# A change to a kernel

A Trainium2 kernel in Tile. Each change is traced through the code before it is run; then its result is given, and at the end why.

## The inputs

From the reference program:

~~~python
D_MODEL = 2048
BATCH = 1
SEQ = 256
DEPTH = 2
DEC_BATCH = 8
DEC_SEQ = 1
PAST_LEN = 1024
PAGE_SIZE = 128
D_MIX = D_MODEL
EPS = 1e-6
ATT_HEAD_DIM = 64
ATT_HEADS = D_MIX // (4 * ATT_HEAD_DIM)
ATT_KV_HEADS = max(1, ATT_HEADS // 4)
ATT_GROUP = ATT_HEADS // ATT_KV_HEADS
D_ATT = ATT_HEADS * ATT_HEAD_DIM
WINDOW = 128
ROPE_THETA = 500000.0
ROPE_DIM = ATT_HEAD_DIM // 4
SSM_HEAD_DIM = 64
SSM_HEADS = D_MIX // (2 * SSM_HEAD_DIM)
D_SSM = SSM_HEADS * SSM_HEAD_DIM
SSM_GROUPS = 2
D_STATE = 128
CONV_WIDTH = 4
CONV_DIM = D_SSM + 2 * SSM_GROUPS * D_STATE
SSM_CHUNK = 128
MLSTM_HEADS = 4
MLSTM_HEAD_DIM = D_MIX // (4 * MLSTM_HEADS)
D_MLSTM = MLSTM_HEADS * MLSTM_HEAD_DIM
MLSTM_CHUNK = 128
D_FF = 4 * D_MODEL
IN_WIDTH = D_ATT + 2 * ATT_KV_HEADS * ATT_HEAD_DIM + D_SSM + CONV_DIM + SSM_HEADS + 4 * D_MLSTM + 2 * MLSTM_HEADS
kernel_name = 'hybrid_swa_ssd_mlstm_step'
~~~

The reference program's inputs, by name, type and shape:

~~~text
x_prompt: float32 [1, 256, 2048]
x_sample: float32 [8, 1, 2048]
cache_swa_k: float32 [2, 8, 128, 2, 64]
cache_swa_v: float32 [2, 8, 128, 2, 64]
state_conv: float32 [2, 8, 3, 1536]
state_ssm: float32 [2, 8, 16, 64, 128]
state_mlstm_C: float32 [2, 8, 4, 128, 128]
state_mlstm_n: float32 [2, 8, 4, 128]
state_mlstm_m: float32 [2, 8, 4]
w_norm_mix: float32 [2, 2048]
w_in: float32 [2, 2048, 5400]
attn_sinks: float32 [2, 2, 4]
conv_w: float32 [2, 4, 1536]
conv_b: float32 [2, 1536]
dt_bias: float32 [2, 16]
a_log: float32 [2, 16]
d_skip: float32 [2, 16]
w_norm_ssm: float32 [2, 1024]
igate_b: float32 [2, 4]
fgate_b: float32 [2, 4]
w_norm_mlstm: float32 [2, 512]
w_out: float32 [2, 2048, 2048]
w_norm_mlp: float32 [2, 2048]
w_up: float32 [2, 2048, 8192]
w_down: float32 [2, 8192, 2048]
w_norm_final: float32 [2048]
~~~

## The kernel

This version passes the check below. Parts that the changes do not touch are left out, as marked.

~~~python
from contextlib import ExitStack
import numpy as np
import concourse.bass as bass
from concourse import mybir
from concourse._compat import with_exitstack
F32 = mybir.dt.float32
F32R = mybir.dt.float32r
BF16 = mybir.dt.bfloat16
I32 = mybir.dt.int32
AF = mybir.ActivationFunctionType
ALU = mybir.AluOpType
AX = mybir.AxisListType
PSUM = bass.MemoryType.PSUM
L = 2
P = 128
T = 264
NS = 8
# ... lines 18 to 23 left out
C_ID, C_COS, C_SIN, C_SEL, C_MLO, C_MUP, C_SS, C_SV, C_SK, C_N = 0, 128, 392, 656, 720, 848, 976, 984, 992, 1000
BUDGET = 1.7
class Half:
    def __init__(self, src, rhs, first, last, done, need=()):
        self.src, self.rhs, self.first, self.last, self.done, self.need = src, rhs, first, last, done, need
@with_exitstack
def trunk(ctx, tc, I, O):
    nc = tc.nc
    vec, act, pool, pe = nc.vector, nc.scalar, nc.gpsimd, nc.tensor
    tt, stt, ts = vec.tensor_tensor, vec.scalar_tensor_tensor, vec.tensor_scalar
    ptt = pool.tensor_tensor
    A = act.activation
    MUL, ADD, SUB, MAX, MIN = ALU.mult, ALU.add, ALU.subtract, ALU.max, ALU.min
    cp = ctx.enter_context(tc.tile_pool(name="cp", bufs=1))
# ... lines 38 to 40 left out
    def st(shape, tag, dt=F32, bufs=1):
        return sp.tile(list(shape), dt, name=tag, tag=tag, bufs=bufs)
    def acc_tile():
        return ps.tile([P, T], F32, name="acc", tag="acc", bufs=2)
    def sg_tile(shape):
        return ps.tile(shape, F32, name="sg", tag="sg", bufs=2)
    def ms_tile(shape):
        return ps.tile(shape, F32, name="ms", tag="ms", bufs=4)
    def ra_tile(shape=(P, T)):
        return st(shape, "ra", bufs=3)
    def ac_tile(shape=(P, T)):
        return st(shape, "ac", bufs=3)
    def eA(shape):
        return st(shape, "eA", bufs=2)
    def eB(shape):
        return st(shape, "eB", bufs=2)
# ... lines 57 to 60 left out
    active = []
    evacs = []
    later_ = []
    def setf(name):
        flags[name] = slot[0]
    def ok(name, lag=1):
        return name in flags and slot[0] >= flags[name] + lag
    def wait(*names, lag=1):
        while not all(ok(n, lag) for n in names):
            yield 0.0
# ... lines 71 to 77 left out
    def run_tasks():
        spent = 0.0
        for g in list(active):
            try:
                spent += next(g)
            except StopIteration:
                active.remove(g)
            if spent > BUDGET:
                break
    def run_evacs():
        while evacs:
            fn, need = evacs[0]
            if not all(ok(n) for n in need):
                return
            evacs.pop(0)
# ... lines 93 to 96 left out
        run_later()
        run_tasks()
    xt = cp.tile([P, KB, T], F32, name="xt")
    cst = cp.tile([P, C_SEL], F32, name="cst")
# ... lines 101 to 107 stand in the diff
    ones = cp.tile([P, P], F32, name="ones")
    zeros = cp.tile([64, P], F32, name="zeros")
    sgn = cp.tile([P, 1], F32, name="sgn")
    pool.memset(ones, 1.0)
    warm = st((P, 1), "coef")
    A(out=warm, in_=ones[:, 0:1], func=AF.Exp)
    pool.memset(zeros, 0.0)
    pool.memset(sgn, 1.0)
    pool.memset(sgn[32:64], -1.0)
    identb = cp.tile([P, P], BF16, name="identb")
    maskb = cp.tile([P, 2, P], BF16, name="maskb")
    sel = cp.tile([P, 64], F32R, name="sel")
# ... lines 120 to 122 left out
    ssq = cp.tile([P, T], F32, name="ssq")
    rb = cp.tile([P, T], F32, name="rb")
    UU = [(uh[:, k], ul[:, k]) for k in range(KB)]
    def split(hi, lo, src):
        act.copy(out=hi, in_=src)
# ... lines 128 to 137 stand in the diff
    def square(total, src, first, eng=None):
        f = eng or ptt
        if first:
            f(out=total, in0=src, in1=src, op=MUL)
        else:
            sq = st((P, T), "sqt")
# ... lines 144 to 165 stand in the diff
        RB = "rb" + n_ + "a"
        R, S, M_ = slice(0, 64), slice(0, 32), slice(32, 64)
        lo, hi = slice(0, 64), slice(64, 128)
        t_ = {}
        def setup():
            hv = t_["hv"] = st((P, 60), "hv")
            pool.tensor_scalar(out=hv, in0=V[:, V_CW:V_CW + 60], scalar1=0.5, scalar2=None, op0=MUL)
            coef = t_["coef"] = st((P, 1), "coef")
            A(out=coef, in_=V[:, V_AL:V_AL + 1], func=AF.Exp)
# ... lines 175 to 186 stand in the diff
        def gates(acc):
            G = t_["G"] = st((P, 12, T), "m3")
            graw = G[:, 0]
            tt(out=graw, in0=acc, in1=rb, op=MUL)
            active.insert(0, gates_rows(G))
        def gates_rows(G):
# ... lines 193 to 196 left out
            ts(out=v2, in0=graw[R], scalar1=gb[R], scalar2=sgn[R], op0=ADD, op1=MUL)
            stt(out=nab, in0=v2, scalar=-1.0, in1=v2, op0=MUL, op1=MIN)
            A(out=ex, in_=nab, func=AF.Exp)
            yield 0.6
            ts(out=dn, in0=ex, scalar1=2.0, scalar2=None, op0=ADD)
# ... lines 202 to 206 left out
            ts(out=pl, in0=z2, scalar1=1.0 / 17, scalar2=None, op0=MUL)
            for d in (15, 13):
                stt(out=pl, in0=pl, scalar=1.0 / d, in1=z2, op0=ADD, op1=MUL)
            yield 1.7
            for d in (11, 9, 7, 5, 3):
                stt(out=pl, in0=pl, scalar=1.0 / d, in1=z2, op0=ADD, op1=MUL)
            yield 1.7
            stt(out=lg, in0=pl, scalar=1.0, in1=z, op0=ADD, op1=MUL)
            ts(out=rl, in0=v2, scalar1=0.0, scalar2=None, op0=MAX)
            stt(out=spl, in0=lg, scalar=2.0, in1=rl, op0=MUL, op1=ADD)
            ts(out=dA, in0=spl, scalar1=coef[R], scalar2=None, op0=MUL)
            yield 1.1
            for c in range(2):
# ... lines 220 to 225 stand in the diff
            tt(out=e, in0=itg, in1=abM, op=SUB)
            yield 1.5
            sm = st((P, 8), "sm")
# ... lines 229 to 237 left out
            A(out=emt[M_], in_=mt, func=AF.Exp, scale=-1.0)
            yield 1.5
            Ra = t_["Ra"] = st((P, 256), "Ra", F32R)
            vec.tensor_copy(out=Ra[S], in_=abS[:, 0:256])
            ts(out=Ra[M_], in0=M[:, 0:256], scalar1=-1.0, scalar2=None, op0=MUL)
            tt(out=Ra[64:96], in0=abS[:, 0:256], in1=Ra[S].bitcast(F32), op=SUB)
            stt(out=Ra[96:128], in0=M[:, 0:256], scalar=-1.0, in1=Ra[M_].bitcast(F32), op0=MUL, op1=SUB)
            Rf = G[R, 1, 0:152]
            ea = G[S, 9]
            A(out=ea, in_=abS, func=AF.Exp)
            A(out=Rf[M_, 24:152], in_=M[:, P:256], func=AF.Exp, scale=-1.0, bias=mprev)
# ... lines 249 to 264 left out
            for c in range(2):
                cs = slice(c * P, c * P + P)
                A(out=wk[:, cs], in_=abS[:, cs], func=AF.Exp, scale=-1.0, bias=abS[:, c * P + 127:c * P + 128])
                ts(out=sm[M_, 1 + c:2 + c], in0=M[:, c * P + 127:c * P + 128], scalar1=-1.0, scalar2=None, op0=MUL)
                A(out=Q[M_, 1, cs], in_=e[:, cs], func=AF.Exp, bias=sm[M_, 1 + c:2 + c])
            yield 1.5
            Rb = t_["Rb"] = st((P, 152), "Rb", F32R)
            vec.tensor_copy(out=Rb[R], in_=Rf)
            tt(out=Rb[64:128], in0=Rf, in1=Rb[R].bitcast(F32), op=SUB)
# ... lines 274 to 277 left out
            pool.tensor_scalar(out=eal[S], in0=ident[S, 0:16], scalar1=ea[:, 255:256], scalar2=None, op0=MUL)
            yield 0.9
            yield 0.0
            qps = ms_tile([P, 4, P])
            for i in range(2):
                for c in range(2):
                    pe.transpose(qps[:, i * 2 + c], Q[:, i, c * P:c * P + P], ident)
            qc = t_["qc"] = st((P, 2, P), "qc")
            q2c = t_["q2c"] = st((P, 2, P), "q2c")
            act.copy(out=qc, in_=qps[:, 0:2])
            act.copy(out=q2c, in_=qps[:, 2:4])
            EX = t_["EX"] = st((P, 8, 16), "EX")
# ... lines 290 to 296 stand in the diff
            pe.matmul(xp, lhsT=ones, rhs=eal, start=True, stop=True)
            dec = t_["dec"] = st((P, 16), "dec")
            act.copy(out=dec, in_=xp)
            for h0 in (0, 2):
                xp = ms_tile([P, 2, 152])
                for h in range(2):
                    pe.matmul(xp[:, h], lhsT=sel[:, 32 + h0 + h:33 + h0 + h].to_broadcast([P, P]), rhs=Rb, start=True, stop=True)
                act.copy(out=EG[:, h0:h0 + 2], in_=xp)
            setf("cols" + n_)
            yield 0.3
        swap = [8, 9, 10, 11, 12, 13, 14, 15, 0, 1, 2, 3, 4, 5, 6, 7] + list(range(16, 32))
        def rope(acc, dsts, fl):
            x = ra_tile()
            tt(out=x, in0=acc, in1=rb, op=MUL)
            w = ac_tile()
# ... lines 312 to 328 left out
        def att_v(acc):
# ... lines 330 to 333 left out
            def rest():
# ... lines 335 to 342 left out
                yield from wait("k" + n_)
# ... lines 344 to 361 left out
        def att_prompt():
            yield from wait(*[f"q{j}" + n_ for j in range(4)], "kv" + n_)
            qT, km, vt = t_["qT"], t_["km"], t_["vt"]
            skb = V[:, V_SKB:V_SKB + 8]
            for c in range(2):
                cs = slice(c * P, c * P + P)
# ... lines 368 to 417 left out
                ot = ms_tile([P, 4, P])
# ... lines 419 to 423 left out
        def att_sample():
            yield from wait(*[f"q{j}" + n_ for j in range(4)], "kv" + n_)
            qT, KT, VC, vnew = t_["qT"], t_["KT"], t_["VC"], t_["vnew"]
# ... lines 427 to 450 left out
            dg = st((P, 64), "adg")
# ... lines 452 to 497 left out
        def bcs(i):
            if "bc" not in t_:
                t_["bc"] = st((P, 4, 288), "bc")
            return t_["bc"][:, i]
# ... lines 502 to 505 left out
        def ssd():
            yield from wait("cols" + n_, *[f"cv{8 + i}" + n_ for i in range(4)])
            bc, qc, q2c, Ra, EX = t_["bc"], t_["qc"], t_["q2c"], t_["Ra"], t_["EX"]
            SA, SB, SC, SD = [st((P, 2112), t) for t in ("hA", "lA", "hB", "lB")]
            xdt = [SA[:, 0:1024], SA[:, 1024:2048]]
            btok = SB[:, 0:512].rearrange("p (a n) -> p a n", a=4)
            cbT = SB[:, 512:1024].rearrange("p (a n) -> p a n", a=4)
            xw0, ytok1 = SC[:, 0:1024], SC[:, 1024:2048]
            xw1, S0T = SD[:, 0:1024], SD[:, 1024:2048]
            ytok = [SB[:, 1024:2048], ytok1]
            bp = ms_tile([P, 4, P])
            for c in range(2):
                for g in range(2):
                    pe.transpose(bp[:, 2 * c + g], bc[:, g, c * P:c * P + P], ident)
            act.copy(out=btok, in_=bp)
            cb = ms_tile([P, 4, P])
            for c in range(2):
                cs = slice(c * P, c * P + P)
                for g in range(2):
                    pe.matmul(cb[:, 2 * c + g], lhsT=bc[:, g, cs], rhs=bc[:, 2 + g, cs], start=True, stop=True)
            act.copy(out=cbT, in_=cb)
            cbs = st((P, 2, NS), "cbs")
            tt(out=cbs, in0=bc[:, 0:2, 259:288:4], in1=bc[:, 2:4, 259:288:4], op=MUL)
            yield 0.1
            srow = t_["srow"] = st((P, 4, P), "srow", F32R)
            sr = ms_tile([P, 4, P])
            for i in range(4):
                pe.transpose(sr[:, i], bc[:, i, 160:288], ident)
            act.copy(out=srow, in_=sr)
            tt(out=srow[0:32], in0=sr[96:128], in1=srow[96:128].bitcast(F32), op=SUB)
            cbp = ms_tile([P, 2, NS])
            pe.matmul(cbp, lhsT=ones, rhs=cbs, start=True, stop=True)
            cbb = t_["cbb"] = st((P, 2, NS), "cbb")
            act.copy(out=cbb, in_=cbp)
            yield 0.6
            def x_tokens(jq, c):
                xs = t_["xs"]
                xp = ms_tile([P, 4, P])
                for j in range(4):
                    pe.transpose(xp[:, j], xs[:, 4 * jq + j, c * P:c * P + P], ident)
                xq = xp.rearrange("p j (s d) -> p (j s) d", d=64)
                fs = slice(512 * jq, 512 * jq + 512)
                def col(t, k):
                    return t[:, c, k + 8 * jq:k + 8 * jq + 8].unsqueeze(2).to_broadcast([P, 8, 64])
                def v3(t):
                    return t[:, fs].rearrange("p (h d) -> p h d", d=64)
                tt(out=v3(xdt[c]), in0=xq, in1=col(qc, 64), op=MUL)
                tt(out=v3((xw0, xw1)[c]), in0=xq, in1=col(qc, 96), op=MUL)
            def state(g):
                fs = slice(512 * g, 512 * g + 512)
                s0 = ms_tile([P, 512])
                pe.matmul(s0, lhsT=btok[:, g], rhs=xw0[:, fs], start=True, stop=True)
                act.copy(out=S0T[:, fs], in_=s0)
            def final_state(g):
                fs = slice(512 * g, 512 * g + 512)
                s1 = ms_tile([P, 512])
                pe.matmul(s1, lhsT=btok[:, 2 + g], rhs=xw1[:, fs], start=True, stop=True)
                so = eA([P, 512])
                ptt(out=so.rearrange("p (h d) -> p h d", d=64), in0=S0T[:, fs].rearrange("p (h d) -> p h d", d=64),
                    in1=t_["dec"][:, 8 * g:8 * g + 8].unsqueeze(2).to_broadcast([P, 8, 64]), op=MUL)
# ... lines 566 to 605 stand in the diff
                cs = slice(c * P, c * P + P)
                xs = t_["xs"]
                yp = ms_tile([P, 4, P])
                for j in range(4):
                    hb = 4 * g + j
                    pe.transpose(yp[:, j], ytok[c][:, hb * P:hb * P + P], ident)
                for j in range(4):
                    hb = 4 * g + j
                    stt(out=xs[:, hb, cs], in0=xs[:, hb, cs], scalar=D[:, hb:hb + 1], in1=yp[:, j], op0=MUL, op1=ADD)
                setf(f"y{c}{g}" + n_)
            for jq in range(2):
                yield from wait(*[f"cv{4 * jq + i}" + n_ for i in range(4)])
# ... lines 618 to 624 left out
            active.append(ssm_sample())
# ... lines 626 to 628 left out
            yield 0.0
            final_state(0)
            yield 0.0
# ... lines 632 to 648 stand in the diff
                to_channels(*back.pop(0))
                yield 1.1
            setf("y" + n_)
        def ssm_sample():
            CS = st((P, 8, NS), "CS")
            EX, dtx, srow, xs = t_["EX"], t_["dtx"], t_["srow"], t_["xs"]
            yield from wait("attp" + n_, "atts" + n_)
            S0 = {}
            def load(b):
                S0[b] = st((P, 8, P), "S0", bufs=2)
                nc.sync.dma_start(out=S0[b], in_=I["ssm"][l, b])
            load(0)
            yield 0.0
            load(1)
# ... lines 663 to 665 left out
            for b in range(NS):
                s0 = S0.pop(b)
                bp = sg_tile([P, 4, P])
                pe.matmul(bp, lhsT=ssel[:, b:b + 1].to_broadcast([P, P]), rhs=srow, start=True, stop=True)
# ... lines 670 to 686 left out
            yield from wait("y" + n_)
# ... lines 688 to 691 left out
            tt(out=ys.rearrange("p (g j) b -> p g j b", g=2), in0=dtx.rearrange("p (g j) b -> p g j b", g=2),
               in1=t_["cbb"].unsqueeze(2).to_broadcast([P, 2, 4, NS]), op=MUL)
            tt(out=ys, in0=ys, in1=t1, op=ADD)
            tt(out=t1, in0=xs[:, :, 259:288:4], in1=D.unsqueeze(2).to_broadcast([P, 8, NS]), op=MUL)
            tt(out=xs[:, :, 256:T], in0=ys, in1=t1, op=ADD)
            setf("ys" + n_)
            yield 0.6
        def m_evac(i):
            def f(acc):
# ... lines 701 to 703 left out
                if i < 4:
                    stt(out=dst, in0=acc, scalar=KSC, in1=rb, op0=MUL, op1=MUL)
                else:
                    tt(out=dst, in0=acc, in1=rb, op=MUL)
# ... lines 708 to 713 stand in the diff
            m3, q2c, qc, EG, Ra = t_["m3"], t_["q2c"], t_["qc"], t_["EG"], t_["Ra"]
            mk, mv, mq = m3[:, 0:4], m3[:, 4:8], m3[:, 8:12]
            MC = st((P, 2112), "hB")
            MD = st((P, 2112), "lB")
# ... lines 718 to 722 left out
            for c in range(2):
                cs = slice(c * P, c * P + P)
                kp = ms_tile([P, 4, P])
                for h in range(4):
                    pe.transpose(kp[:, h], mk[:, h, cs], ident)
                tt(out=kw[:, c], in0=kp, in1=q2c[:, c, 32:36].unsqueeze(2).to_broadcast([P, 4, P]), op=MUL)
                vp = ms_tile([P, 4, P])
                for h in range(4):
                    pe.transpose(vp[:, h], mv[:, h, cs], ident)
                act.copy(out=vt1[:, c, :, 0:P], in_=vp)
                yield 0.6
            kws, qgs, n0s, dsum, qk = [t_.setdefault(k, st((P, 4, NS), k)) for k in ("kws", "qgs", "n0s", "dsum", "qk")]
            nc.sync.dma_start(out=n0s, in_=I["mn"][l])
# ... lines 736 to 775 left out
            prev = None
            for c in (0, 1, 2):
                cs = slice(c * P, c * P + P)
# ... lines 779 to 797 left out
                if c < 2:
                    sg = sg_tile([P, 4, P])
# ... lines 800 to 802 left out
                    E = eA([P, 4, P])
                    for h in range(4):
                        A(out=E[:, h], in_=sg[:, h], func=AF.Exp, bias=qc[:, c, 32 + h:33 + h])
                    qkp = sg_tile([P, 4, P])
                    for h in range(4):
                        pe.matmul(qkp[:, h], lhsT=mk[:, h, cs], rhs=mq[:, h, cs], start=True, stop=True)
                    sw = eB([P, 4, P])
                    tt(out=sw, in0=qkp, in1=E, op=MUL)
# ... lines 811 to 814 left out
                if prev is not None:
                    pcs = slice(pc * P, pc * P + P)
                    stt(out=den, in0=den, scalar=-1.0, in1=den, op0=MUL, op1=MAX)
                    tt(out=den, in0=den, in1=q2c[:, pc, 64 + 32 - 32:68], op=MAX)
                    vec.reciprocal(out=r_, in_=den)
                    stt(out=v_, in0=n2, scalar=1.0 / 128, in1=r_, op0=MUL, op1=MUL)
                    tt(out=v_, in0=v_, in1=r_, op=MUL)
                    ts(out=v_, in0=v_, scalar1=EPS, scalar2=None, op0=ADD)
                    rsqrt(y_, v_, x_)
                    stt(out=x_, in0=y_, scalar=0.5, in1=r_, op0=MUL, op1=MUL)
                    hn = junk
# ... lines 826 to 831 stand in the diff
                    for h in range(4):
                        A(out=num[:, h, pcs], in_=hp[:, h], func=AF.Copy, scale=V[:, V_NML + h:V_NML + h + 1])
                    yield 0.0
                prev = nprev
            setf("mp" + n_)
        def mlstm_sample():
# ... lines 838 to 842 left out
            def load(b2):
                mCs[b2] = st((P, 2, 4, P), "S0", bufs=2)
                nc.sync.dma_start(out=mCs[b2], in_=I["mC"][l, :, 2 * b2:2 * b2 + 2])
            load(0)
            load(1)
            yield 0.0
            sums = ms_tile([P, 2, 4, NS])
            pe.matmul(sums[:, 0], lhsT=ones, rhs=qk, start=True, stop=True)
            pe.matmul(sums[:, 1], lhsT=ones, rhs=dsum, start=True, stop=True)
# ... lines 852 to 854 left out
            for b2 in range(4):
                mC = mCs.pop(b2)
                pr = tb((P, 2, 4, P))
                for i in range(2):
                    b = 2 * b2 + i
                    qb = ms_tile([P, 4, P])
                    pe.matmul(qb, lhsT=ssel[:, 8 + b:9 + b].to_broadcast([P, P]), rhs=row, start=True, stop=True)
                    tt(out=pr[:, i], in0=qb, in1=mC[:, i], op=MUL)
                    ptt(out=mC[:, i], in0=mC[:, i], in1=EG[:, :, b].unsqueeze(2).to_broadcast([P, 4, P]), op=MUL)
# ... lines 864 to 866 left out
                for h in range(4):
                    A(out=pr[:, 1, h], in_=pr[:, 1, h], func=AF.Copy, accum_out=cqs[:, h, 2 * b2 + 1:2 * b2 + 2])
                for i in range(2):
                    b = 2 * b2 + i
                    kb = ms_tile([P, 4, P])
                    pe.matmul(kb, lhsT=ssel[:, 16 + b:17 + b].to_broadcast([P, P]), rhs=row, start=True, stop=True)
                    tt(out=kv[:, i], in0=kb, in1=vws[:, :, b].unsqueeze(2).to_broadcast([P, 4, P]), op=MUL)
                ptt(out=mC, in0=mC, in1=kv, op=ADD)
                nc.sync.dma_start(out=O["C_s"][l, :, 2 * b2:2 * b2 + 2], in_=mC)
                if b2 + 2 < 4:
                    load(b2 + 2)
                yield 1.9
            tt(out=cqs, in0=cqs, in1=EG[:, :, 0:8], op=MUL)
            ns, sq = st((P, 4, NS), "ns"), st((P, 4, NS), "nsq")
# ... lines 881 to 887 stand in the diff
            stt(out=d_, in0=sb[:, 1], scalar=-1.0, in1=sb[:, 1], op0=MUL, op1=MAX)
            tt(out=d_, in0=d_, in1=EG[:, :, 16:24], op=MAX)
            vec.reciprocal(out=r_, in_=d_)
            stt(out=v_, in0=n2, scalar=1.0 / 128, in1=r_, op0=MUL, op1=MUL)
            tt(out=v_, in0=v_, in1=r_, op=MUL)
            ts(out=v_, in0=v_, scalar1=EPS, scalar2=None, op0=ADD)
            rsqrt(y_, v_, d_)
            stt(out=y_, in0=y_, scalar=0.5, in1=r_, op0=MUL, op1=MUL)
            tt(out=ns, in0=ns, in1=y_, op=MUL)
            tt(out=t_["num"][:, :, 256:T], in0=ns, in1=V[:, V_NML:V_NML + 4].unsqueeze(2).to_broadcast([P, 4, NS]), op=MUL)
            setf("mso" + n_)
            yield 1.3
        def z_evac(j):
            g = j // 4
            def f(acc):
                zt = ra_tile()
                tt(out=zt, in0=acc, in1=rb, op=MUL)
                th = ac_tile()
                A(out=th, in_=zt, func=AF.Tanh, scale=0.5)
                def rest():
                    yield 0.0
                    yield from wait("ys" + n_)
                    if j % 4 == 0:
                        t_["ysq"] = st((P, T), "ysq")
                    y = t_["xs"][:, j, 0:T]
                    stt(out=zt, in0=th, scalar=1.0, in1=zt, op0=ADD, op1=MUL)
# ... lines 914 to 957 stand in the diff
        cbs_ += [conv(8 + i, lambda i=i: bcs(i)) for i in range(4)]
        cbs_ += [conv(i, lambda i=i: xss(i)) for i in range(8)]
        cbs_ += [m_evac(i) for i in range(12)] + [z_evac(j) for j in range(8)] + [o_evac(h) for h in range(4)]
        items = []
        for g, f in enumerate(cbs_):
# ... lines 963 to 970 stand in the diff
                if hf == 1:
# ... lines 972 to 978 stand in the diff
    def group_items(src, rhs, done, need_evac):
        f = (lambda k: rhs[k]) if isinstance(rhs, list) else rhs
        return [Half(src[:, 0:8], f, True, False, None), Half(src[:, 8:16], lambda k: f(8 + k), False, True, (done, need_evac))]
    def x_done(g, wcol, rbname):
        make_u(g, wcol)
        square(ssq, xt[:, g], g == 0)
        if g == KB - 1:
            active.insert(0, norm_rb(rbname))
    def norm_rb(name):
        yield 0.0
        yield from spread_rsqrt(ssq, 1.0 / 2048, EPS, rb, name)
    def mlp(l):
        t_ = {}
        RB = f"rb{l}b"
        def hid(k):
            if "h" not in t_:
                t_["h"] = [st((P, 8, T), t, F32R) for t in ("hA", "lA", "hB", "lB")]
            h = t_["h"]
            return h[2 * (k // 8)][:, k % 8], h[2 * (k // 8) + 1][:, k % 8]
        def up_evac(g):
            def f(acc):
# ... lines 1000 to 1022 left out
    def last_block(g):
        if not yw:
            a, b = st((P, 12, T), "m3"), st((P, 4, T), "bc")
            yw.extend([a[:, k] for k in range(12)] + [b[:, k] for k in range(4)])
        A(out=yw[g], in_=xt[:, g], func=AF.Copy, scale=wfin[:, g:g + 1])
        square(ssq, xt[:, g], g == 0, tt if g == KB - 1 else ptt)
# ... lines 1029 to 1033 left out
    def load(i):
        if i < len(items):
            raws[i] = wp.tile([P, 8, P], F32, name="raw", bufs=3)
            nc.sync.dma_start(out=raws[i], in_=items[i].src)
    def cut(i):
        if i < len(items):
            raw = raws.pop(i)
            h = wp.tile([P, 8, P], F32R, name="hi", bufs=3)
            o = wp.tile([P, 8, P], F32R, name="lo", bufs=3)
            split(h, o, raw)
# ... lines 1044 to 1076 stand in the diff
    pool.tensor_copy(out=maskb.rearrange("p a b -> p (a b)"), in_=cst2[:, C_MLO - C_SEL:C_MLO - C_SEL + 2 * P])
    pool.tensor_copy(out=identb, in_=ident)
    acc = None
    for i, it in enumerate(items):
        slot[0] += 1
        if getattr(it, "pre", None):
            it.pre()
        run_evacs()
        load(i + 4)
# ... lines 1086 to 1095 stand in the diff
            pe.matmul(acc, lhsT=h[:, k], rhs=rh, start=it.first and k == 0, stop=False)
            pe.matmul(acc, lhsT=h[:, k], rhs=rl, start=False, stop=False)
        for k in range(8):
            pe.matmul(acc, lhsT=o[:, k], rhs=it.rhs(k)[0], start=False, stop=it.last and k == 7)
        if it.last:
            fn, need = it.done
            evacs.append((lambda fn=fn, a=acc: fn(a), need))
    while evacs or active or later_:
        tick()
    for _ in spread_rsqrt(ssq, 1.0 / 2048, EPS, rb, "end"):
# ... lines 1106 to 1112 left out
def _constants():
    c = np.zeros((P, C_N), np.float32)
    c[:, C_ID:C_ID + P] = np.eye(P)
    for h in range(64):
        c[h, C_SEL + h] = c[h + 64, C_SEL + h] = 1.0
    pp, ff = np.arange(P)[:, None], np.arange(P)[None, :]
    c[:, C_MLO:C_MLO + P] = np.where(pp > ff, -1e30, 0.0)
    c[:, C_MUP:C_MUP + P] = np.where(ff > pp, -1e30, 0.0)
    inv = np.power(np.float32(500000.0), -np.arange(8, dtype=np.float32) / np.float32(8)).astype(np.float32)
    pos = np.concatenate([np.arange(256), np.full(NS, 1024)]).astype(np.float32)
    ang = (inv[:, None] * pos[None, :]).astype(np.float32).astype(np.float64)
    c[:, C_COS:C_COS + T] = 1.0
    for base in (0, 64):
        c[base:base + 8, C_COS:C_COS + T] = c[base + 8:base + 16, C_COS:C_COS + T] = np.cos(ang)
        c[base:base + 8, C_SIN:C_SIN + T] = -np.sin(ang)
        c[base + 8:base + 16, C_SIN:C_SIN + T] = np.sin(ang)
    for b in range(NS):
# ... lines 1130 to 1141 stand in the diff
    f = np.float32
    x = np.concatenate([x_prompt[0], x_sample[:, 0]], 0).T.reshape(KB, P, T).transpose(1, 0, 2)
    heads = [h for j in range(4) for h in (j, 4 + j)]
    s = dict(q=0, k=512, v=640, z=768, xbc=1792, dt=3328, mq=3344, mk=3856, mv=4368, mo=4880, mi=5392, mf=5396)
    wg = np.zeros((L, 2048, P), f)
# ... lines 1147 to 1149 left out
    wq = np.concatenate([w_in[:, :, 64 * h:64 * h + 64] for h in heads], 2)
    win = np.concatenate([
        wg, w_in[:, :, s['k']:s['k'] + 128], w_in[:, :, s['v']:s['v'] + 128], wq,
        w_in[:, :, s['xbc'] + 1024:s['xbc'] + 1536], w_in[:, :, s['xbc']:s['xbc'] + 1024],
# ... lines 1154 to 1161 stand in the diff
    v = np.zeros((L, P, V_N), f)
    v[:, :, V_NMIX:V_NMIX + 16] = w_norm_mix.reshape(L, KB, P).transpose(0, 2, 1)
    v[:, :, V_NMLP:V_NMLP + 16] = w_norm_mlp.reshape(L, KB, P).transpose(0, 2, 1)
# ... lines 1165 to 1177 left out
    v[:, :, V_SKC] = np.tile(sk, (1, 16))
    v[:, 32:36, V_M0:V_M0 + 8] = state_mlstm_m.transpose(0, 2, 1)
    kt = np.zeros((L, P, NS, 129), f)
    kt[:, :, :, :128] = cache_swa_k.reshape(L, NS, 128, P).transpose(0, 3, 1, 2)
    vc = cache_swa_v.reshape(L, NS, 128, P).transpose(0, 2, 1, 3)
# ... lines 1183 to 1192 stand in the diff
def _returned(r):
    y = r["y"].transpose(2, 1, 0).reshape(T, 2048)
    mt = r["mt"]
    k_s = r["k_s"][:, :, :, 1:].transpose(0, 2, 3, 1).reshape(L, NS, 128, 2, 64)
    v_s = np.concatenate([r["v_s"][:, 1:].transpose(0, 2, 1, 3), r["v_new"].transpose(0, 2, 1)[:, :, None]], 2)
    cs = r["conv_s"].reshape(L, P, 12, NS, 4)[..., 1:].transpose(0, 3, 4, 2, 1).reshape(L, NS, 3, 1536)
    out = (
# ... lines 1200 to 1205 left out
        k_s, v_s.reshape(L, NS, 128, 2, 64), cs,
        r["ssm_s"].reshape(L, NS, 2, 64, 8, P).transpose(0, 1, 4, 2, 3, 5).reshape(L, NS, 16, 64, P),
        r["C_s"].transpose(0, 2, 3, 4, 1), r["n_s"].transpose(0, 3, 2, 1), mt[:, :, 1:].transpose(0, 2, 1))
    return tuple(np.ascontiguousarray(a) for a in out)
def kernel(**inputs):
    import concourse.bacc as bacc
    import concourse.tile as tile
    from concourse.bass_utils import run_bass_kernel_spmd
# ... lines 1214 to 1225 left out
~~~

## The check

Each version is built for the chip and then run in the instruction-level simulator with its race detector on. The run must end, and the outputs must be finite and agree with the reference within bounds. A version can fail by a data race, a semaphore race, a deadlock, NaN or inf, wrong values, a read of memory that it has not written, or a refusal by the build. The simulator fills memory that was never written with NaN and refuses most reads of bytes that still belong to an earlier tile. Tile gives a tile its slot at its first write; tiles of one tag take their slots in the order in which the code first writes them, while other ready work may be reordered; a deadlock over slots is found when the kernel is built.

## Change 1, to the kernel above

~~~diff
--- before.py
+++ after.py
@@ -101,7 +101,6 @@
     cst2 = tb([P, C_N - C_SEL])
     vecs = [cp.tile([P, V_N], F32, name=f"vec{l}") for l in range(L)]
     wfin = cp.tile([P, KB], F32, name="wfin")
-    nc.scalar.dma_start(out=vecs[0], in_=I["vecs"][0])
     ident = cst[:, C_ID:C_ID + P]
     cosT = cst[:, C_COS:C_COS + T]
     sinT = cst[:, C_SIN:C_SIN + T]
@@ -128,10 +127,13 @@
         tt(out=lo, in0=src, in1=hi.bitcast(F32), op=SUB)
     def rsqrt(y, v, t):
         ts(out=y.bitcast(I32), in0=v.bitcast(I32), scalar1=-0.5, scalar2=1597463007.0, op0=MUL, op1=ADD)
-        for _ in range(3):
-            stt(out=t, in0=y, scalar=-0.5, in1=y, op0=MUL, op1=MUL)
-            tt(out=t, in0=t, in1=v, op=MUL)
-            stt(out=y, in0=t, scalar=1.5, in1=y, op0=ADD, op1=MUL)
+        stt(out=t, in0=y, scalar=0.375 ** 0.5, in1=y, op0=MUL, op1=MUL)
+        tt(out=t, in0=t, in1=v, op=MUL)
+        stt(out=t, in0=t, scalar=-1.25 / 0.375 ** 0.5, in1=t, op0=ADD, op1=MUL)
+        stt(out=y, in0=t, scalar=1.875, in1=y, op0=ADD, op1=MUL)
+        stt(out=t, in0=y, scalar=-0.5, in1=y, op0=MUL, op1=MUL)
+        tt(out=t, in0=t, in1=v, op=MUL)
+        stt(out=y, in0=t, scalar=1.5, in1=y, op0=ADD, op1=MUL)
     def make_u(j, wcol):
         A(out=uh[:, j], in_=xt[:, j], func=AF.Copy, scale=wcol)
         stt(out=ul[:, j], in0=xt[:, j], scalar=wcol, in1=uh[:, j].bitcast(F32), op0=MUL, op1=SUB)
@@ -144,22 +146,14 @@
             f(out=sq, in0=src, in1=src, op=MUL)
             f(out=total, in0=total, in1=sq, op=ADD)
     def spread_rsqrt(total, scale, eps, out, name):
-        cps = ms_tile([P, 3])
-        for c, t0 in enumerate((0, P, T - P)):
-            pe.matmul(cps[:, c:c + 1], lhsT=total[:, t0:t0 + P], rhs=ones[:, 0:1], start=True, stop=True)
-        w = st((P, 9), "nrm", bufs=2)
-        ts(out=w[:, 0:3], in0=cps, scalar1=scale, scalar2=eps, op0=MUL, op1=ADD)
-        rsqrt(w[:, 3:6], w[:, 0:3], w[:, 6:9])
-        dg = st((P, T), "sqt")
-        for c in range(2):
-            ts(out=dg[:, c * P:c * P + P], in0=ident, scalar1=w[:, 3 + c:4 + c], scalar2=None, op0=MUL)
-        ts(out=dg[:, 256:T], in0=ident[:, 120:P], scalar1=w[:, 5:6], scalar2=None, op0=MUL)
-        yield 1.2
         s = ms_tile([P, T])
-        pe.matmul(s, lhsT=ones, rhs=dg, start=True, stop=True)
-        act.copy(out=out, in_=s)
+        pe.matmul(s, lhsT=ones, rhs=total, start=True, stop=True)
+        v, t = total, ac_tile()
+        ts(out=v, in0=s, scalar1=scale, scalar2=eps, op0=MUL, op1=ADD)
+        yield 0.3
+        rsqrt(out, v, t)
         setf(name)
-        yield 0.0
+        yield 3.5
     def mixers(l):
         V = vecs[l]
         n_ = f"{l}"
@@ -175,12 +169,10 @@
             pool.tensor_scalar(out=coef, in0=coef, scalar1=-1.0, scalar2=None, op0=MUL)
             t_["scv"] = st((P, 12, 32), "scv")
             t_["pco"] = st((P, 12, 3), "pco")
-            t_["psel"] = st((P, 8, P), "bc", F32R)
             t_["KT"] = st((P, NS, 129), "S0", bufs=2)
             t_["VC"] = st((P, NS, P), "S0", bufs=2)
             nc.sync.dma_start(out=t_["KT"], in_=I["kt"][l])
             nc.sync.dma_start(out=t_["VC"], in_=I["vc"][l])
-            nc.gpsimd.dma_start(out=t_["psel"], in_=I["psel"].bitcast(F32R))
             nc.sync.dma_start(out=t_["scv"], in_=I["scv"][l])
             if l + 1 < L:
                 nc.sync.dma_start(out=vecs[l + 1], in_=I["vecs"][l + 1])
@@ -220,6 +212,9 @@
                 cs = slice(c * P, c * P + P)
                 vec.tensor_tensor_scan(out=ab[:, cs], data0=dA[:, cs], data1=zeros, initial=0.0, op0=ADD, op1=ADD)
             vec.tensor_copy(out=ab[:, 256:T], in_=dA[:, 256:T])
+            psel = st((P, 8, P), "bc", F32R)
+            pool.tensor_copy(out=psel.rearrange("p j (s i) -> p (j s) i", s=2),
+                             in_=sel[:, 0:16].bitcast(F32).unsqueeze(2).to_broadcast([P, 16, 64]))
             itg, e, M, mt = [G[M_, i] for i in range(8, 12)]
             abS, abM = G[S, 7], G[M_, 7]
             ts(out=itg, in0=graw[64:96], scalar1=gb[64:96], scalar2=None, op0=ADD)
@@ -290,7 +285,7 @@
             EG = t_["EG"] = st((P, 4, 152), "EG")
             xp = ms_tile([P, 8, 16])
             for j in range(8):
-                pe.matmul(xp[:, j], lhsT=t_["psel"][:, j], rhs=Rb[:, 0:16], start=True, stop=True)
+                pe.matmul(xp[:, j], lhsT=psel[:, j], rhs=Rb[:, 0:16], start=True, stop=True)
             act.copy(out=EX, in_=xp)
             yield 0.3
             xp = ms_tile([P, 16])
@@ -566,40 +561,41 @@
                 tt(out=so, in0=s1, in1=so, op=ADD)
                 later(lambda: nc.sync.dma_start(out=O["ssm_p"][l, :, fs], in_=so))
             ybank = {}
-            def seg(c, q):
-                cs = slice(c * P, c * P + P)
-                sg = sg_tile([P, 4, P])
-                pe.matmul(sg, lhsT=identb, rhs=maskb[:, 0].unsqueeze(1).to_broadcast([P, 4, P]), start=True, stop=False)
-                for i in range(4):
-                    h = 4 * q + i
-                    pe.matmul(sg[:, i], lhsT=sel[:, h:h + 1].to_broadcast([P, P]), rhs=Ra[:, cs], start=False, stop=i == 3)
-                E = eA([P, 4, P])
-                for i in range(4):
-                    A(out=E[:, i], in_=sg[:, i], func=AF.Exp, bias=qc[:, c, 4 * q + i:4 * q + i + 1])
-                wT = eB([P, 4, P])
-                tt(out=wT, in0=E, in1=cbT[:, 2 * c + q // 2].unsqueeze(1).to_broadcast([P, 4, P]), op=MUL)
-                return c, q, wT
-            def intra(c, q, wT):
-                cs = slice(c * P, c * P + P)
-                g = q // 2
+            def seg(p):
+                sg = sg_tile([P, 2, 2, P])
+                pe.matmul(sg.rearrange("p i c t -> p (i c) t"), lhsT=identb, rhs=maskb[:, 0].unsqueeze(1).to_broadcast([P, 4, P]),
+                          start=True, stop=False)
+                for i in range(2):
+                    pe.matmul(sg[:, i].rearrange("p c t -> p (c t)"), lhsT=sel[:, 2 * p + i:2 * p + i + 1].to_broadcast([P, P]),
+                              rhs=Ra, start=False, stop=i == 1)
+                E = eA([P, 2, 2, P])
+                for i in range(2):
+                    for c in range(2):
+                        A(out=E[:, i, c], in_=sg[:, i, c], func=AF.Exp, bias=qc[:, c, 2 * p + i:2 * p + i + 1])
+                wT = eB([P, 2, 2, P])
+                cbg = cbT.rearrange("p (c g) n -> p g c n", c=2)[:, p // 4]
+                for i in range(2):
+                    tt(out=wT[:, i], in0=E[:, i], in1=cbg, op=MUL)
+                return p, wT
+            def intra(p, wT):
+                g = p // 4
                 fs = slice(512 * g, 512 * g + 512)
-                if q % 2 == 0:
-                    ybank[c, g] = ms_tile([P, 512])
-                    if c == 1:
-                        yi = ms_tile([P, 512])
-                        pe.matmul(yi, lhsT=bc[:, 2 + g, cs], rhs=S0T[:, fs], start=True, stop=True)
-                        tt(out=ytok[1][:, fs].rearrange("p (h d) -> p h d", d=64), in0=yi.rearrange("p (h d) -> p h d", d=64),
-                           in1=q2c[:, 1, 96 + 8 * g:104 + 8 * g].unsqueeze(2).to_broadcast([P, 8, 64]), op=MUL)
-                yb = ybank[c, g]
-                for i in range(4):
-                    h = 4 * q + i
-                    pe.matmul(yb[:, 64 * (h % 8):64 * (h % 8) + 64], lhsT=wT[:, i], rhs=xdt[c][:, 64 * h:64 * h + 64], start=True, stop=True)
-                if q % 2 == 1:
-                    if c == 0:
-                        act.copy(out=ytok[0][:, fs], in_=yb)
-                    else:
-                        tt(out=ytok[1][:, fs], in0=yb, in1=ytok[1][:, fs], op=ADD)
-                    back.append((c, g))
+                if p % 4 == 0:
+                    yi = ms_tile([P, 512])
+                    pe.matmul(yi, lhsT=bc[:, 2 + g, P:256], rhs=S0T[:, fs], start=True, stop=True)
+                    tt(out=ytok[1][:, fs].rearrange("p (h d) -> p h d", d=64), in0=yi.rearrange("p (h d) -> p h d", d=64),
+                       in1=q2c[:, 1, 96 + 8 * g:104 + 8 * g].unsqueeze(2).to_broadcast([P, 8, 64]), op=MUL)
+                    for c in range(2):
+                        ybank[c, g] = ms_tile([P, 512])
+                for i in range(2):
+                    h = 2 * p + i
+                    for c in range(2):
+                        pe.matmul(ybank[c, g][:, 64 * (h % 8):64 * (h % 8) + 64], lhsT=wT[:, i, c], rhs=xdt[c][:, 64 * h:64 * h + 64],
+                                  start=True, stop=True)
+                if p % 4 == 3:
+                    act.copy(out=ytok[0][:, fs], in_=ybank[0, g])
+                    tt(out=ytok[1][:, fs], in0=ybank[1, g], in1=ytok[1][:, fs], op=ADD)
+                    back.extend([(0, g), (1, g)])
             back = []
             D = V[:, V_D:V_D + 8]
             def to_channels(c, g):
@@ -632,17 +628,16 @@
             final_state(1)
             yield 0.0
             prev = None
-            for c in range(2):
-                for q in range(4):
-                    ready = list(back)
-                    if prev is not None:
-                        intra(*prev)
-                    prev = seg(c, q)
-                    yield 0.9
-                    for x in ready:
-                        to_channels(*x)
-                        back.remove(x)
-                        yield 1.1
+            for p in range(8):
+                ready = list(back)
+                if prev is not None:
+                    intra(*prev)
+                prev = seg(p)
+                yield 0.9
+                for x in ready:
+                    to_channels(*x)
+                    back.remove(x)
+                    yield 1.1
             intra(*prev)
             yield 0.7
             while back:
@@ -708,6 +703,8 @@
                 setf(f"m{i}" + n_)
                 if i == 11:
                     active.append(mlstm())
+                    active.append(att_mix())
+                    active.append(x_mix())
             return f
         def mlstm():
             yield from wait("m11" + n_, "y" + n_, "ys" + n_)
@@ -826,6 +823,7 @@
                     for hh in range(4):
                         A(out=hn[:, hh], in_=nps[hh // 2][:, hh % 2, 0:P], func=AF.Copy, scale=x_[:, hh:hh + 1])
                     yield 1.2
+                    yield 0.0
                     hp = ms_tile([P, 4, P])
                     for h in range(4):
                         pe.transpose(hp[:, h], hn[:, h], ident)
@@ -881,7 +879,8 @@
             tt(out=ns, in0=mv[:, :, 256:T], in1=sb[:, 0], op=MUL)
             tt(out=ns, in0=ns, in1=cqs, op=ADD)
             tt(out=sq, in0=ns, in1=ns, op=MUL)
-            yield 0.3
+            yield 0.9
+            yield 0.0
             n2 = ms_tile([P, 4, NS])
             pe.matmul(n2, lhsT=ones, rhs=sq, start=True, stop=True)
             d_, r_, v_, y_ = [st((P, 4, NS), f"ms{i}") for i in range(4)]
@@ -914,44 +913,47 @@
                     tt(out=y, in0=y, in1=zt, op=MUL)
                     square(t_["ysq"], y, j % 4 == 0)
                     if j % 4 == 3:
-                        active.append(y_norm(g, t_["ysq"]))
+                        active.insert(0, y_norm(g, t_["ysq"]))
                     yield 0.7
                 active.insert(0, rest())
             return f
         def y_norm(g, ysq):
-            yield 0.0
-            if g == 0:
-                t_["YH"], t_["YL"] = st((P, 8, T), "hA", F32R), st((P, 8, T), "lA", F32R)
+            yield from wait(("xa", "xb")[g] + n_)
             rs = st((P, T), "Bb")
             yield from spread_rsqrt(ysq, 1.0 / 512, 4 * EPS, rs, f"rs{g}" + n_)
             for j in range(4 * g, 4 * g + 4):
                 y = t_["xs"][:, j, 0:T]
                 stt(out=y, in0=y, scalar=V[:, V_NSSM + j:V_NSSM + j + 1], in1=rs, op0=MUL, op1=MUL)
-                split(t_["YH"][:, j], t_["YL"][:, j], y)
+                split(t_["mh"][g][:, j % 4], t_["ml"][g][:, j % 4], y)
                 yield 0.75
             setf(f"mix{g}" + n_)
+        def mix_tiles(g):
+            a, b = (("hA", "lA"), ("hB", "lB"))[g]
+            t_.setdefault("mh", {})[g], t_.setdefault("ml", {})[g] = st((P, 8, T), a, F32R), st((P, 8, T), b, F32R)
+        def att_mix():
+            yield from wait("y" + n_, "attp" + n_, "atts" + n_)
+            mix_tiles(0)
+            for j in range(4):
+                split(t_["mh"][0][:, 4 + j], t_["ml"][0][:, 4 + j], t_["qT"][:, j])
+                yield 0.4
+            setf("xa" + n_)
         def x_mix():
             yield from wait("mp" + n_)
-            XH, XL = t_["XH"], t_["XL"] = st((P, 8, T), "hB", F32R), st((P, 8, T), "lB", F32R)
-            qT = t_["qT"]
-            for j in range(4):
-                split(XH[:, j], XL[:, j], qT[:, j])
-                yield 0.4
-            setf("xa" + n_)
+            mix_tiles(1)
+            setf("xb" + n_)
         def o_evac(h):
             def f(acc):
                 if h == 0:
-                    active.append(x_mix())
                     t_["ot"] = tb((P, 4, T))
                 ot = t_["ot"][:, h]
                 tt(out=ot, in0=acc, in1=rb, op=MUL)
                 A(out=ot, in_=ot, func=AF.Tanh, scale=0.5)
                 def rest():
-                    yield from wait("xa" + n_, "mso" + n_)
+                    yield from wait("xb" + n_, "mso" + n_)
                     stt(out=ot, in0=ot, scalar=1.0, in1=t_["num"][:, h], op0=ADD, op1=MUL)
-                    split(t_["XH"][:, 4 + h], t_["XL"][:, 4 + h], ot)
+                    split(t_["mh"][1][:, 4 + h], t_["ml"][1][:, 4 + h], ot)
                     setf(f"h{h}" + n_)
-                    yield 0.7
+                    yield 1.3
                 active.append(rest())
             return f
         cbs_ = [gates, att_k, att_v] + [att_q(j) for j in range(4)]
@@ -963,8 +965,7 @@
             items += group_items(I["w_in"][l, g], UU, f, [RB])
         items[0].pre = setup
         def mix_rhs(hf):
-            a, b = (("YH", "YL"), ("XH", "XL"))[hf]
-            return lambda k: (t_[a][:, k], t_[b][:, k])
+            return lambda k: (t_["mh"][hf][:, k], t_["ml"][hf][:, k])
         def out_evac(hf, g):
             def f(acc):
                 tt(out=xt[:, g], in0=acc, in1=xt[:, g], op=ADD)
@@ -972,7 +973,7 @@
                     x_done(g, V[:, V_NMLP + g:V_NMLP + g + 1], "rb" + n_ + "b")
             return f
         for hf in range(2):
-            need = (["mix0" + n_, "mix1" + n_], [f"h{h}" + n_ for h in range(4)])[hf]
+            need = (["mix0" + n_], ["mix1" + n_] + [f"h{h}" + n_ for h in range(4)])[hf]
             for g in range(KB):
                 items.append(Half(I["w_out"][l, hf, g], mix_rhs(hf), True, True, (out_evac(hf, g), []), need))
         return items
@@ -1044,33 +1045,36 @@
             splits[i] = (h, o)
     def load_x(eng, a, b):
         eng.dma_start(out=xt[:, a:b], in_=I["x"][:, a:b])
+    load(0)
+    nc.sync.dma_start(out=vecs[0], in_=I["vecs"][0])
     load_x(nc.sync, 0, 2)
-    load_x(nc.scalar, 2, 4)
-    load(0)
+    load_x(nc.sync, 2, 4)
     load_x(nc.sync, 4, 8)
-    load_x(nc.scalar, 8, 12)
+    load_x(nc.sync, 8, 12)
     load(1)
     load_x(nc.sync, 12, 16)
     load(2)
-    nc.scalar.dma_start(out=cst2, in_=I["cst"][:, C_SEL:C_N])
-    nc.scalar.dma_start(out=cst, in_=I["cst"][:, 0:C_SEL])
-    nc.scalar.dma_start(out=wfin, in_=I["wfin"])
+    nc.sync.dma_start(out=cst2, in_=I["cst"][:, C_SEL:C_N])
+    nc.sync.dma_start(out=cst, in_=I["cst"][:, 0:C_SEL])
+    nc.sync.dma_start(out=wfin, in_=I["wfin"])
     xsq = [st((P, 8, T), t) for t in ("hA", "lA")]
+    cut(0)
     for j in range(KB):
         make_u(j, vecs[0][:, V_NMIX + j:V_NMIX + j + 1])
         if j % 4 == 3:
             k = (j - 3) % 8
             ptt(out=xsq[j // 8][:, k:k + 4], in0=xt[:, j - 3:j + 1], in1=xt[:, j - 3:j + 1], op=MUL)
-        if j == 3:
-            cut(0)
-        if j == 11:
+        if j == 13:
             cut(1)
-    for x in xsq:
-        tt(out=x[:, 0:4], in0=x[:, 0:4], in1=x[:, 4:8], op=ADD)
-    tt(out=xsq[0][:, 0:4], in0=xsq[0][:, 0:4], in1=xsq[1][:, 0:4], op=ADD)
-    tt(out=xsq[0][:, 0:2], in0=xsq[0][:, 0:2], in1=xsq[0][:, 2:4], op=ADD)
-    tt(out=ssq, in0=xsq[0][:, 0], in1=xsq[0][:, 1], op=ADD)
-    active.append(norm_rb("rb0a"))
+    def first_sums():
+        for x in xsq:
+            tt(out=x[:, 0:4], in0=x[:, 0:4], in1=x[:, 4:8], op=ADD)
+        yield 2.4
+        tt(out=xsq[0][:, 0:4], in0=xsq[0][:, 0:4], in1=xsq[1][:, 0:4], op=ADD)
+        tt(out=xsq[0][:, 0:2], in0=xsq[0][:, 0:2], in1=xsq[0][:, 2:4], op=ADD)
+        tt(out=ssq, in0=xsq[0][:, 0], in1=xsq[0][:, 1], op=ADD)
+        yield from norm_rb("rb0a")
+    active.append(first_sums())
     load(3)
     pool.tensor_copy(out=sel, in_=cst2[:, 0:64])
     pool.tensor_copy(out=ssel, in_=cst2[:, C_SS - C_SEL:C_SS - C_SEL + 24])
@@ -1086,10 +1090,10 @@
         cut(i + 2)
         run_later()
         run_tasks()
-        while not all(ok(n) for n in it.need) or (it.first and len(evacs) > 1):
+        while not all(ok(n) for n in it.need) or (it.first and len(evacs) > (3 if i < 10 else 1)):
             tick()
         if it.first:
-            acc = acc_tile()
+            acc = ms_tile([P, T]) if 4 <= i < 8 else acc_tile()
         h, o = splits.pop(i)
         for k in range(8):
             rh, rl = it.rhs(k)
@@ -1130,12 +1134,7 @@
         c[99 + 4 * b, C_SS + b] = c[3 + 4 * b, C_SS + b] = 1.0
         c[56 + b, C_SK + b] = c[88 + b, C_SK + b] = 1.0
         c[120 + b, C_SV + b] = c[24 + b, C_SV + b] = 1.0
-    psel = np.zeros((P, 8, P), np.float32)
-    for j in range(8):
-        for s in range(2):
-            for off in (0, 64):
-                psel[off + 2 * j + s, j, 64 * s:64 * s + 64] = 1.0
-    return c, psel
+    return c
 def _layouts(x_prompt, x_sample, cache_swa_k, cache_swa_v, state_conv, state_ssm, state_mlstm_C, state_mlstm_n,
              state_mlstm_m, w_norm_mix, w_in, attn_sinks, conv_w, conv_b, dt_bias, a_log, d_skip, w_norm_ssm,
              igate_b, fgate_b, w_norm_mlstm, w_out, w_norm_mlp, w_up, w_down, w_norm_final):
@@ -1154,8 +1153,8 @@
         w_in[:, :, s['mk']:s['mk'] + 512], w_in[:, :, s['mv']:s['mv'] + 512], w_in[:, :, s['mq']:s['mq'] + 512],
         w_in[:, :, s['z']:s['z'] + 1024], w_in[:, :, s['mo']:s['mo'] + 512]], 2)
     win = win.reshape(L, KB, P, G_IN, P).transpose(0, 3, 2, 1, 4)
-    wo_x = np.concatenate([w_out[:, 64 * h:64 * h + 64] for h in heads] + [w_out[:, 1536:2048]], 1)
-    wo = np.stack([w_out[:, 512:1536], wo_x], 1)
+    wo = np.stack([
+        np.concatenate([w_out[:, 512:1024]] + [w_out[:, 64 * h:64 * h + 64] for h in heads], 1), w_out[:, 1024:2048]], 1)
     wo = wo.reshape(L, 2, 8, P, KB, P).transpose(0, 1, 4, 3, 2, 5)
     wu = w_up.reshape(L, KB, P, 64, P).transpose(0, 3, 2, 1, 4)
     wd = w_down.reshape(L, 4, KB, P, KB, P).transpose(0, 1, 4, 3, 2, 5)
@@ -1183,10 +1182,10 @@
     scv = np.zeros((L, P, 12, NS, 4), f)
     scv[..., :3] = state_conv.reshape(L, NS, 3, 12, P).transpose(0, 4, 3, 1, 2)
     ssm = state_ssm.reshape(L, NS, 8, 2, 64, P).transpose(0, 1, 3, 4, 2, 5).reshape(L, NS, P, 8, P)
-    c, psel = _constants()
+    c = _constants()
     return dict(x=x, w_in=win, w_out=wo, w_up=wu, w_down=wd, vecs=v, wfin=w_norm_final.reshape(KB, P).T, kt=kt, vc=vc,
                 scv=scv.reshape(L, P, 12, 32), ssm=ssm, mC=state_mlstm_C.transpose(0, 4, 1, 2, 3),
-                mn=state_mlstm_n.transpose(0, 3, 2, 1), cst=c, psel=psel)
+                mn=state_mlstm_n.transpose(0, 3, 2, 1), cst=c)
 OUTS = dict(y=(P, KB, T), mt=(L, 4, 9), ssm_p=(L, P, 1024), ssm_s=(L, NS, P, 8, P), conv_p=(L, P, 12, 3),
             conv_s=(L, P, 12, 32), C_p=(L, P, 4, P), n_p=(L, P, 4), C_s=(L, P, NS, 4, P), n_s=(L, P, 4, NS),
             k_p=(L, P, P), v_p=(L, P, P), k_s=(L, P, NS, 129), v_s=(L, P, NS, P), v_new=(L, P, NS))
~~~

### Trace

1. Hunks in order.
- `vecs[0]` load moves to `nc.sync`.
- `rsqrt`: one second-order step, one Newton step.
- `spread_rsqrt`: ones-matmul of `total` into an `ms` tile, `v` aliases `total`, scratch from tag `ac` (bufs=3).
- `psel` DMA removed; built by GpSimd from `sel` in `gates_rows`, tag `bc` (bufs=1), F32R; matmul reads it.
- `seg`/`intra`: head pairs p=0..7, both chunks; `sg` [P,2,2,P]; two `ybank` tiles on `ms`.
- `att_mix`, `x_mix` started at `m11`; yields changed.
- `mh`/`ml` on tags `hA`,`lA`,`hB`,`lB`; new flag `xb`; `need` lists and host `wo` changed.
- Prologue: loads on sync, `cut(0)` earlier, `first_sums` a task.
- Main loop: up to 3 pending evacs for i<10; `acc` from `ms` for i=4..7.
- Host `psel` removed.

2. `rsqrt`. With s=√0.375 and u=y²v: t=s·u; then (t−1.25/s)·t = 0.375u²−1.25u; y·(1.875−1.25u+0.375u²) is the second-order expansion; at u=1 the factor is 1.0. The seed error of about 3.5% (u off by 7%) leaves 5/16·0.07³≈1e-4; Newton gives 1.5·(1e-4)²≈2e-8. The first `stt` writes t before reading it and v is never written. Accuracy is at fp32 level.

3. `spread_rsqrt`. `pe.matmul(s, lhsT=ones, rhs=total)` gives column sums on all 128 partitions; 264 fp32 = 1056 B, inside a bank. `ts(out=v, in0=s...)` overwrites `total` after the matmul read, which Tile tracks. Is `ssq` needed later? `square(ssq, xt[:, g], g == 0)` restarts it at g=0 of the next norm, many items later. Is `t` ordered in tag `ac`? It is created before `yield 0.3` but first written in `rsqrt`, and all its uses are traced in that one resume, so write order has no gap. For `ysq`: `y_norm(0, ysq)` now waits on `xa` while z_evac(4) makes a new `ysq` tile with bufs=1. If `xa` came late, the new tile's first write on Pool would wait for readers traced later. `xa` needs `y`,`attp`,`atts` and four yields; z `rest` waits for `ys`, which follows `y` and `attp`,`atts` (`ssm_sample`), so `xa` is normally set first. For g=1 no later `ysq` exists within the layer.

4. `psel`. `_constants` sets `c[h, C_SEL + h] = c[h + 64, C_SEL + h] = 1.0`. The copy gives psel[p, j, 64s+i] = sel[p, 2j+s], which is 1 at p=2j+s and 2j+s+64: identical to the removed host table. Shapes: out [P,16,64], in [P,16,64]. `sel` is written by `pool.tensor_copy(out=sel...)` before the main loop. SBUF only, legal for GpSimd, and F32R output matches that `sel` copy's dtype pattern.

5. Tag `bc` order. Before, `psel` was written at `setup`, ahead of everything. Now it is first written part way through `gates_rows`, and `t_["bc"]` is first written by `conv(8)`. Groups: 0 gates, 1 k, 2 v, 3..6 q, 7 conv(8), so conv(8) is items 14,15 and its evac runs at slot 17 or later (slot = i+1). `first_sums`: slot 1 `yield 2.4`; slot 2 the sums then `yield 0.0` of `norm_rb`; slot 3 matmul, `yield 0.3`; slot 4 `setf("rb0a")`. `ok` holds at slot 5, where `gates` and `att_k` evacs run. `gates_rows` takes one step per slot: the printed yields 0.6, (hidden), 1.7, 1.7, 1.1 place the `psel` write near slot 10. The `psel` matmuls come after yields 1.5, 1.5, (hidden), 1.5, 0.9, 0.0, near slot 16 to 17, plus hidden yields. Could conv(8) write `bc` before those matmuls are traced? In the old version the `while` loop stalled at i=4 (two evacs) until RB, also with several ticks, and the matmul had the same position relative to it; now item indices run about two slots further ahead. If the `bc` write were traced first, it waits on the slot until the `psel` matmul finishes, which depends on `Rb` from vector instructions traced later. The scheduler reorders ready work but keeps the first-write order within a tag, so that need not cycle. The body of `conv` and the hidden yields are left out, so the exact slot cannot be fixed.

6. PSUM at the start. Items 0..3 use both `acc` slots, items 4..7 two `ms` slots. `s` of `rb0a` is written at slot 3, before item 4, and released by `ts`. At i=4 evacs drain at slot 5 in layer 0, so at most groups 2,3 hold `ms`, leaving two slots. Item 8 calls `acc_tile()` after gates and k were evacuated. The count test `> 3` allows four pending accumulators, matching 2+2 slots.

7. `seg`. Mask matmul with start=True covers all 512 columns; the two selectors write 256 columns each with `rhs=Ra` [P,256], accumulating where bits are set. Layout (i,c,t) matches `Ra` columns (c t). Bias `qc[:, c, 2p+i]` is head h, chunk c. `cbT` index is 2c+g; `"p (c g) n -> p g c n"` with c=2 picks [P,2,P] for g=p//4; heads 0..7 (p=0..3) give g=0, p=7 gives heads 14,15, g=1. `eA`/`eB` sizes remain 2 KiB.

8. `intra`. p=0: `yi` read at once, two `ybank` tiles. Each matmul is start=True, stop=True on its own 64 columns; the Trainium skill, PSUM — Partial Sum Buffer, states that the first flag clears bits and not data, so earlier columns persist. p=0..3 fill columns 0..511 before the read at p=3. `ms` pressure: two banks held across four steps; at p=4 `yi` and two new banks follow release of the g=0 pair, with `yp` in `to_channels` as the third or fourth. `ssm_sample` uses `sg` in its printed lines; `mlstm` waits for `y`. Other `ms` users are short-lived where printed. `back` ends with (0,1),(1,1), drained by `while back`.

9. Mix tiles. `att_mix` waits `y`, after which `SA`,`SB` (hA, lA) are finished by `to_channels`. `x_mix` waits `mp` before taking hB, lB from `MC`,`MD`; first writes happen in `y_norm(1)` (after `xb`) or `o_evac` rest (after `xb`,`mso`). If `mlstm_sample` still reads `MC`/`MD` after `mp` (its `row`, `kv` definitions are left out), the `y_norm(1)` split waits for release; the old `x_mix` wrote these tags at the same flag with only `mp`. Half 0 rows: `w_out[512:1024]` for y blocks 0..3, then attention in `heads` order at 4..7. Half 1: `w_out[1024:2048]` is y 4..7 then mLSTM. These match `j % 4` and `4 + j`/`4 + h`. `need` for half 0 is `mix0`, which implies `xa`; half 1 needs `mix1` and `h0..h3`. No flag cycle: `xb` needs `mp`, independent of z.

10. Prologue. `load(0)` precedes `cut(0)`; `load(1)` precedes `cut(1)`; `load(3)` takes raw slot 0 after `cut(0)`. `xsq` on hA, lA is consumed by slot 2, long before `ssd`. `vecs[0]` is loaded before `make_u`.

11. Weighing. Values, indices and host layouts agree on every printed line. The remaining exposure is a slot deadlock on tag `bc` or `ysq`, possible only through hidden timing. The riskiest new access is the `psel` write into `bc`; it precedes conv(8) by several slots, as the yields of `gates_rows` place it near slot 10. A pass is the forecast.

Verdict before the run: it passes the check (chance of passing: 66 in 100).

### Result

The version passed the check.

## Why change 1 passed

A near version produced NaN or inf:

~~~text
NonfiniteError: dt.float32@sg_2444_set+256:[[512, 128], [1, 128]]_acted has 3570 nonfinite elements, 21.78955078125%
~~~

From that version to this one:

~~~diff
--- before.py
+++ after.py
@@ -519,5 +519,5 @@
                 for g in range(2):
                     pe.matmul(cb[:, 2 * c + g], lhsT=bc[:, g, cs], rhs=bc[:, 2 + g, cs], start=True, stop=True)
-            stt(out=cbT, in0=maskb[:, 0].unsqueeze(1).to_broadcast([P, 4, P]), scalar=0.0, in1=cb, op0=ALU.is_ge, op1=MUL)
+            act.copy(out=cbT, in_=cb)
             cbs = st((P, 2, NS), "cbs")
             tt(out=cbs, in0=bc[:, 0:2, 259:288:4], in1=bc[:, 2:4, 259:288:4], op=MUL)
@@ -564,7 +564,9 @@
             def seg(p):
                 sg = sg_tile([P, 2, 2, P])
+                pe.matmul(sg.rearrange("p i c t -> p (i c) t"), lhsT=identb, rhs=maskb[:, 0].unsqueeze(1).to_broadcast([P, 4, P]),
+                          start=True, stop=False)
                 for i in range(2):
                     pe.matmul(sg[:, i].rearrange("p c t -> p (c t)"), lhsT=sel[:, 2 * p + i:2 * p + i + 1].to_broadcast([P, P]),
-                              rhs=Ra, start=True, stop=True)
+                              rhs=Ra, start=False, stop=i == 1)
                 E = eA([P, 2, 2, P])
                 for i in range(2):
@@ -574,5 +576,5 @@
                 cbg = cbT.rearrange("p (c g) n -> p g c n", c=2)[:, p // 4]
                 for i in range(2):
-                    stt(out=wT[:, i], in0=E[:, i], scalar=1.0, in1=cbg, op0=MIN, op1=MUL)
+                    tt(out=wT[:, i], in0=E[:, i], in1=cbg, op=MUL)
                 return p, wT
             def intra(p, wT):
~~~

The exposed place is the rewritten `seg`, where `Exp` runs over all 128×128 entries of each `sg[:, i, c]`. The first matmul of the group keeps it finite: `lhsT=identb, rhs=maskb[:, 0]...` with `start=True, stop=False` over all 512 columns. From the code, `C_MLO` holds -1e30 where `pp > ff`, so the exponent there is hugely negative and `E` is 0. The two selector matmuls have `start=False` on 256 columns each. The Trainium skill, PSUM — Partial Sum Buffer, states that such a matmul adds where an earlier matmul wrote, so the mask survives.

The near version dropped that matmul, gave the selectors `start=True, stop=True`, and masked afterwards through `is_ge` on `cbT` and `MIN` with 1.0 on `E`. Unmasked, the non-causal entries likely hold the decay difference with the growing sign, and `Exp` overflows. The message names the `_acted` result of `sg_2444_set+256`, one [128,128] slice, likely i=1, c=0: 3570 of 16384 elements, 21.79%, fewer than the 8128 entries with `pp > ff`. The rule comes from the message: a nonfinite activation result stops the run, before the clamp is reached. On the chip, `MIN` might have turned inf into 1.0 (not run).

The trace in hindsight. One claim in step 5 is false: the old `while` loop did not stall at i=4. In the old code `norm_rb` yields at slot 1, `spread_rsqrt` yields 1.2 at slot 2 and sets `rb0a` at slot 3, so the `gates` evac runs at slot 4 and `att_k`'s at slot 5, before the test on `len(evacs)`. The new order runs the `gates` evac one slot later, at slot 5, so the items are about one slot further ahead of it, not two. The verdict did not turn on this. Step 7 decided it: the mask matmul opens the bank over 512 columns and the selectors accumulate on it. It checked flags, layout and `cbT` indices, but did not say that the mask is what keeps `Exp` finite. Step 11 ranked the `psel` write into tag `bc` as the riskiest access; the near run points at `seg`. Steps 3, 5, 8 and 9 rested on left-out lines: the timing of `xa`, hidden yields and `conv`, other `ms` users, readers of `MC`/`MD`. The pass settles that the build found no slot deadlock on `bc`, `ysq`, `ms` or `hB`/`lB`.

To carry over. When a change reshapes a PSUM accumulation that feeds `Exp` over a causal block, check that the -1e30 mask matmul still opens the group across every column and that the later matmuls keep `start=False`. A clamp or zero mask placed after the `Exp` comes too late for the simulator's nonfinite check.
